# A change to a kernel

A Trainium2 kernel in raw Bass. Each change is traced through the code before it is run; then its result is given, and at the end why.

## The inputs

From the reference program:

~~~python
D_MODEL = 1024
BATCH = 1
SEQ = 256
DEPTH = 1
DEC_BATCH = 1
DEC_SEQ = 512
PAST_LEN = 128
GRID_W = 64
N_HEADS = 16
N_KV_HEADS = 4
HEAD_DIM = 64
ATTN_Q_WIDTH = N_HEADS * HEAD_DIM
ATTN_KV_WIDTH = N_KV_HEADS * HEAD_DIM
ROPE_THETA = 10000.0
Q_BLOCK = 128
SG_WIDTH = 1024
SG_GROUPS = 8
SG_GROUP_DIM = SG_WIDTH // SG_GROUPS
SG_CHUNK = 128
N_BRANCHES = 2
IN_SPLITS = (ATTN_Q_WIDTH,
             ATTN_Q_WIDTH + ATTN_KV_WIDTH,
             ATTN_Q_WIDTH + 2 * ATTN_KV_WIDTH,
             ATTN_Q_WIDTH + 2 * ATTN_KV_WIDTH + 2 * SG_WIDTH)
IN_WIDTH = ATTN_Q_WIDTH + 2 * ATTN_KV_WIDTH + 2 * SG_WIDTH + N_BRANCHES * D_MODEL
N_MEM = 256
XA_HEADS = 4
XA_HEAD_DIM = D_MODEL // XA_HEADS
PEER_HEADS = 8
PEER_N_KEYS = 128
PEER_N_EXPERTS = PEER_N_KEYS * PEER_N_KEYS
PEER_D_KEY = 256
PEER_HALF = PEER_D_KEY // 2
PEER_TOPK = 16
PEER_TOKEN_BLOCK = 128
EPS = 1e-6
kernel_name = 'hybrid_gqa_sgu_peer_encoder'
~~~

The reference program's inputs, by name, type and shape:

~~~text
x_prompt: float32 [1, 256, 1024]
x_sample: float32 [1, 512, 1024]
mem_prompt: float32 [1, 256, 1024]
mem_sample: float32 [1, 256, 1024]
norm_mix_g: float32 [1, 1024]
w_in: float32 [1, 1024, 5632]
q_norm_g: float32 [1, 64]
k_norm_g: float32 [1, 64]
sg_norm_g: float32 [1, 1024]
sg_w: float32 [1, 8, 128, 128]
sg_b: float32 [1, 8, 128]
w_attn_o: float32 [1, 1024, 1024]
w_sg_o: float32 [1, 1024, 1024]
w_out: float32 [1, 1024, 1024]
norm_xa_g: float32 [1, 1024]
norm_mem_g: float32 [1, 1024]
wq_xa: float32 [1, 1024, 1024]
wkv_xa: float32 [1, 1024, 2048]
wo_xa: float32 [1, 1024, 1024]
norm_ffn_g: float32 [1, 1024]
w_peer_q: float32 [1, 1024, 2048]
peer_k1: float32 [1, 8, 128, 128]
peer_k2: float32 [1, 8, 128, 128]
expert_down: float32 [1, 16384, 1024]
expert_up: float32 [1, 16384, 1024]
final_norm_g: float32 [1024]
~~~

## The kernel

This version passes the check below. Parts that the changes do not touch are left out, as marked.

~~~python
from contextlib import ExitStack
import numpy as np
import concourse.bass as bass
from concourse import mybir
F32 = mybir.dt.float32
F32R = mybir.dt.float32r
I32 = mybir.dt.int32
BF16 = mybir.dt.bfloat16
U32 = mybir.dt.uint32
ALU = mybir.AluOpType
ACT = mybir.ActivationFunctionType
AX_X = mybir.AxisListType.X
P = 128
D = 1024
KB = D // P
CH = 512
HK = KB // 2
SAMPLE, PROMPT = 512, 256
SEQS = [(0, SAMPLE // P), (SAMPLE // P, PROMPT // P)]
NT = (SAMPLE + PROMPT) // P
TOK = NT * P
NH, NKV, HD = 16, 4, 64
MEM = 256
XH, XD = 4, 256
NSEQ = 2
NM = NSEQ * MEM // P
G_SG = 8
PH, NK, TOPK = 8, 128, 16
NE = PH * TOPK
EPS = 1e-6
LOWEST = -3.4e38
ND = SAMPLE // P
NG = NT - ND
# ... lines 34 to 36 left out
W_KV, W_Q, W_U, W_VS, W_GA, W_GS = 0, 1, 3, 5, 7, 9
W_AO, W_SO, W_OUT, W_XKV, W_XQ, W_XO, W_PQ, W_END = 11, 13, 15, 17, 21, 23, 25, 29
class Pool:
# ... lines 40 to 44 left out
    def carried(self, name, increments):
        if name not in Pool.shared:
            Pool.shared[name] = [self.sem(name), 0]
        sem, base = Pool.shared[name]
        Pool.shared[name][1] = base + increments
        return sem, base
    def __init__(self, nc, ctx):
        self.nc, self.ctx = nc, ctx
    def sb(self, name, shape, dt=F32):
        return self.ctx.enter_context(self.nc.sbuf_tensor(name, shape, dt))
# ... lines 55 to 88 stand in the diff
    def __init__(self, nc, ctx, tag):
        m = Pool(nc, ctx)
        self.ready = m.sem(f"{tag}_ready")
        self.freed = m.sem(f"{tag}_freed")
# ... lines 93 to 100 left out
def project_tokens(pe, st, h0, nchunks, T, tiles, lin, o, between=None):
    n = len(tiles)
# ... lines 103 to 109 stand in the diff
                for k in range(HK):
                    cols = slice(t * P, (t + 1) * P)
                    kk = half * HK + k
                    last = three(pe, lin[:, i, :], (part(T[0], kk, cols), part(T[1], kk, cols)),
                                 (st.hi[:, h % 2, k, :], st.lo[:, h % 2, k, :]),
                                 start=(kk == 0), stop=(kk == KB - 1))
                if half == 1:
                    last.then_inc(o.ready, 1)
                elif i == n - 1:
# ... lines 119 to 130 stand in the diff
                for k in range(HK):
                    kk = half * HK + k
# ... lines 133 to 139 left out
                elif i == n - 1:
                    last.then_inc(st.used, 1)
                if between is not None:
                    between(c, half, i)
FEATURES = [(cb, 0, True, cb, slice(0, SAMPLE), cb + 1) for cb in range(4)] + [
    (4 + cb // 2, (cb % 2) * PROMPT, cb % 2 == 0, cb, slice(SAMPLE, TOK), 6 if cb < 2 else 8)
    for cb in range(4)]
class Turn:
# ... lines 148 to 158 stand in the diff
                last = pe.transpose(self.lin[:, n % 6, t * P:(t + 1) * P],
                                    self.src[:, t0 + t, k * P:(k + 1) * P], self.ident[:])
            last.then_inc(self.turned, 1)
    def act(self, act):
        for n, (k, t0, nt) in enumerate(self.steps):
            act.wait_ge(self.turned, self.base + n + 1)
            scale = 1.0 if self.gain is None else self.gain[:, k:k + 1]
            act.activation(part(self.T[0], k, slice(t0 * P, (t0 + nt) * P)), self.lin[:, n % 6, 0:nt * P], ACT.Copy,
                           scale=scale).then_inc(self.hi, 1)
    def dve(self, dve):
        for n, (k, t0, nt) in enumerate(self.steps):
            dve.wait_ge(self.hi, self.base + n + 1)
            scale = 1.0 if self.gain is None else self.gain[:, k:k + 1]
            cols = slice(t0 * P, (t0 + nt) * P)
            dve.scalar_tensor_tensor(out=part(self.T[1], k, cols), in0=self.lin[:, n % 6, 0:nt * P], scalar=scale,
                                     in1=part(self.T[0], k, cols).bitcast(F32), op0=ALU.mult,
                                     op1=ALU.subtract).then_inc(self.lo, 1)
    def wait(self, eng):
        eng.wait_ge(self.lo, self.base + len(self.steps))
class Norm:
    def __init__(self, nc, ctx, tag, src, tiles, junk=None):
        m = Pool(nc, ctx)
# ... lines 181 to 222 stand in the diff
        sq = mm.sb("sq", [P, 2, CH])
        hss, hms, hsd, hr = (mm.sb(x, [P, 2, 8]) for x in ("hss", "hms", "hsd", "hr"))
        qn, ra, rb = mm.sb("qn", [P, CH]), mm.sb("ra", [P, CH]), mm.sb("rb", [P, CH])
        STG = 2
        stage = mm.sb("stage", [P, STG, CH])
        x_in = [mm.sem(f"x_in{t}") for t in range(NT)]
        small_in, table_done = mm.sem("small_in"), mm.sem("table_done")
# ... lines 230 to 236 left out
        def wait_odd(eng, h):
            if h >= 2 and h % 2 == 1 and h < st.n:
                eng.wait_ge(o.ready, NT * (h // 2))
        with nc.Block() as block:
            @block.sync
# ... lines 242 to 251 stand in the diff
                for i, n in enumerate(spills):
                    c, t = n // NT, n % NT
                    dst = U if c < 5 else GA if c < 9 else GS
                    pool.wait_ge(o.freed, n + 1)
                    pool.dma_start(dst[t, :, (c + 1) % 2 * CH:((c + 1) % 2 + 1) * CH], stage[:, i % STG, :]).then_inc(
                        spilled[i % STG], 16)
                for i in range(STG):
                    pool.wait_ge(spilled[i], 16 * len(spills[i::STG]))
# ... lines 260 to 267 stand in the diff
                    if n >= 2:
                        pe.wait_ge(copied, n - 1)
                    for b in range(4):
                        last = pe.transpose(tr[:, n % 2, b * P:(b + 1) * P], rope[:, n % 2, b * P:(b + 1) * P], ident[:])
                    last.then_inc(turned, 1)
                def between(c, i):
                    if 1 <= c <= 3:
                        qk_turn((c - 1) * NT + i)
                project_tokens(pe, st, 0, 11, T, range(NT), lin, o, between)
            @block.scalar
            def _(act):
# ... lines 279 to 286 left out
                def copy(n):
                    c, t = n // NT, n % NT
                    act.wait_ge(turned, n + 1)
                    src = tr[:, n % 2, :].rearrange("p (b f) -> p b f", b=4)
                    dst = (kT[:, :, t * P:(t + 1) * P] if c == 0 else
# ... lines 292 to 400 left out
def attention(nc, tag, T, ident, lin, tr, units, heads, outs, width_of, scores_of, scale):
    with ExitStack() as ctx:
# ... lines 403 to 407 left out
        scored, maxed, negated, exped, inverted, normed, turned, copied, valued, out_hi, out_lo = (
            m.sem(f"{tag}_{x}") for x in ("scored", "maxed", "negated", "exped", "inverted", "normed", "turned",
                                          "copied", "valued", "out_hi", "out_lo"))
# ... lines 411 to 415 left out
        with nc.Block() as block:
# ... lines 417 to 479 left out
            def _(dve):
                def norm(u):
# ... lines 482 to 493 left out
                            dve.tensor_tensor(part(T[1], p["block"], cols), tr[:, n % 2, 0:cols.stop - cols.start],
                                              part(T[0], p["block"], cols).bitcast(F32), ALU.subtract).then_inc(out_lo, 1)
# ... lines 496 to 504 left out
def self_attention(nc, T, qT, kT, v_sb, ident, lin, tr):
# ... lines 506 to 509 left out
    def scores_of(u):
        s, h, t = u
        t0 = SEQS[s][0]
        rows = slice(h % 2 * HD, (h % 2 + 1) * HD)
        return [(qT[rows, h // 2, (t0 + t) * P:(t0 + t + 1) * P], kT[rows, kv_of(h), span(s)])]
    outs = [{"head": i, "bank": i // 2, "rows": slice(h % 2 * HD, (h % 2 + 1) * HD), "opens": h % 2 == 0,
             "ends": h % 2 == 1, "block": h // 2, "cols": span(s),
# ... lines 517 to 527 stand in the diff
        side = m.sb("side", [P, RING, CH])
        ug = m.sb("ug", [P, 2, NT, P])
        tmp = m.sb("tmp", [P, CH])
        turn_s = Turn(nc, ctx, "sgt", Y, T, lin, ident, None, NT)
        turn_g = Turn(nc, ctx, "mixt", G, T, lin, ident, None, NT)
        small_in = m.sem("sg_small_in")
        side_in = [m.sem(f"side_in{i}") for i in range(RING)]
        side_used = m.sem("side_used")
        ug_in = [m.sem(f"ug_in{i}") for i in range(2)]
        o, o2, o3 = (Outputs(nc, ctx, x) for x in ("attn_o", "sg_o", "mix_o"))
        sg_ready, sg_done, tmp_done = m.sem("sg_ready"), m.sem("sg_done"), m.sem("sg_tmp")
        NO = 2 * NT
        SGP = [(g, t0, n) for g in range(G_SG) for t0, n in SEQS]
# ... lines 541 to 547 stand in the diff
                    pool.dma_start(dst, src).then_inc(small_in, 16)
                for g in range(2):
                    pool.dma_start(ug[:, g], U[:, :, g * P:(g + 1) * P].rearrange("t p f -> p t f")).then_inc(ug_in[g], 16)
                for n in range(3 * NO):
                    j, c, t = n // NO, n // NT % 2, n % NT
                    if j == 1 and n % NO == 0:
                        for g in range(2, G_SG):
                            pool.wait_ge(sg_done, 2 * g - 2)
                            pool.dma_start(ug[:, g % 2], U[:, :, g * P:(g + 1) * P].rearrange("t p f -> p t f")).then_inc(
                                ug_in[g % 2], 16)
                    if n >= RING:
                        r = n - RING
                        pool.wait_ge((o.freed, side_used, o3.freed)[r // NO], r % NO + 1)
                    src = (GA[t], GS[t], A["x"][t * P:(t + 1) * P, :])[j]
# ... lines 562 to 568 stand in the diff
                for n, (g, t0, nt) in enumerate(SGP):
                    if n >= 6:
                        pe.wait_ge(sg_done, n - 5)
                    pe.matmul(lin[:, n % 6, 0:nt * P], sgw[:, g, :], Y[:, t0:t0 + nt, g * P:(g + 1) * P], start=True,
                              stop=True).then_inc(sg_ready, 1)
# ... lines 574 to 614 stand in the diff
                    dve.tensor_tensor(tmp[:], lin[:, t, :], s, ALU.mult).then_inc(oo.freed, 1)
                    dve.wait_ge(oo.freed, n + 1)
                    dve.tensor_tensor(G[:, t, cols], G[:, t, cols], tmp[:], ALU.add).then_inc(side_used, 1)
                    dve.wait_ge(side_used, n + 1)
                def residual(oo, n, t, cols, s):
                    dve.tensor_tensor(Y[:, t, cols], lin[:, t, :], s, ALU.add).then_inc(oo.freed, 1)
                each(0, o, gated)
                for n, (g, t0, nt) in enumerate(SGP):
                    dve.wait_ge(sg_ready, n + 1)
                    dve.wait_ge(ug_in[g % 2], 16 * (g // 2 + 1))
                    dve.scalar_tensor_tensor(
                        out=Y[:, t0:t0 + nt, g * P:(g + 1) * P], in0=lin[:, n % 6, 0:nt * P].rearrange("p (t f) -> p t f", t=nt),
                        scalar=sgb[:, g:g + 1], in1=ug[:, g % 2, t0:t0 + nt, :], op0=ALU.add, op1=ALU.mult).then_inc(sg_done, 1)
# ... lines 628 to 707 stand in the diff
    qT = G[:].rearrange("p t d -> p (t d)").rearrange("p (b n) -> p b n", b=KB)
    NB = XD // P
    def scores_of(u):
        s, h, t = u
        t += SEQS[s][0]
        return [(qT[:, NB * h + j, t * P:(t + 1) * P], keysT[:, NB * h + j, s * MEM:(s + 1) * MEM]) for j in range(NB)]
    outs = [{"head": i, "bank": NB * i + j, "rows": slice(0, P), "opens": True, "ends": True, "block": NB * h + j,
             "cols": slice(SEQS[s][0] * P, sum(SEQS[s]) * P),
# ... lines 716 to 729 stand in the diff
        place = m.sb("place", [P, TOPK, LOOK], BF16)
        sc = m.sb("sc", [P, 2, 4, NK])
# ... lines 732 to 739 left out
        small_in, chain, place_done = m.sem("rt_small_in"), m.sem("rt_chain"), m.sem("rt_place_done")
        halved, paired, ids_read, parts_ready, parts_read, marked, looked_up, adding = (
            m.sem(f"rt_{x}") for x in ("halved", "paired", "ids_read", "parts_ready", "parts_read", "marked",
                                       "looked_up", "adding"))
        o_x, o_q = Outputs(nc, ctx, "xo"), Outputs(nc, ctx, "pq")
        s_ready, s_copied, s_used, g_shift, g_exp, h_done = (
            m.sem(x) for x in ("s_ready", "s_copied", "s_used", "g_shift", "g_exp", "h_done"))
        NPC = 4
        UNITS = NPC * NT
# ... lines 749 to 761 stand in the diff
                    u = r
                    if u < UNITS:
                        pool.wait_ge(halved, u + 1)
                        v = best[:, u % 2].rearrange("p (h s) a -> p h s a", s=2)
                        pool.tensor_tensor(cand[:, u % 2].rearrange("p h (a b) -> p h a b", a=TOPK),
                                           v[:, :, 0, :].unsqueeze(3).broadcast_to((P, 2, TOPK, TOPK)),
                                           v[:, :, 1, :].unsqueeze(2).broadcast_to((P, 2, TOPK, TOPK)),
                                           ALU.add).then_inc(paired, 1)
# ... lines 770 to 776 left out
                    if 0 <= u < UNITS:
# ... lines 778 to 782 left out
                        for half in (8, 4, 2):
                            sums += 1
                            pool.wait_ge(adding, sums)
                            pool.tensor_tensor(pick[:, u % 2, 0:half], pick[:, u % 2, 0:half], pick[:, u % 2, half:2 * half],
                                               ALU.add).then_inc(adding, 1)
# ... lines 788 to 790 left out
                        x = pick[:, u % 2].rearrange("p a (h s j) -> p a h s j", h=2, s=2)
                        pool.tensor_tensor(E12[:, t, :, 2 * c * TOPK:2 * (c + 1) * TOPK].rearrange("p s (h j) -> p h s j", h=2),
# ... lines 793 to 803 stand in the diff
                    if i >= 2:
                        pe.wait_ge(s_copied, i - 1)
                    for j in range(4):
                        last = pe.matmul(tr[:, i % 2, j * NK:(j + 1) * NK], qT[:, j, t * P:(t + 1) * P],
                                         subk[:, 4 * c + j, :], start=True, stop=True)
                    last.then_inc(s_ready, 1)
# ... lines 810 to 830 stand in the diff
                        act.wait_ge(s_ready, i + 1)
                        if i >= 2:
                            act.wait_ge(s_used, i - 1)
                        act.activation(sc[:, i % 2].rearrange("p j k -> p (j k)"), tr[:, i % 2, :], ACT.Copy).then_inc(
                            s_copied, 1)
# ... lines 836 to 849 stand in the diff
            @block.vector
            def _(dve):
                links = 0
                def link(*instructions):
                    nonlocal links
                    for x in instructions:
# ... lines 856 to 873 stand in the diff
                def pick_experts(r):
# ... lines 875 to 916 left out
                    if 0 <= r - 2 < UNITS:
# ... lines 918 to 923 left out
                        dve.tensor_tensor(pick[:, u % 2], part_b[:, u % 2].unsqueeze(1).broadcast_to((P, TOPK, LOOK)),
                                          place[:], ALU.is_equal).then_inc(marked, 1)
                for c in range(NPC):
# ... lines 927 to 937 stand in the diff
                dve.tensor_copy(gsum[:], g[:, :, 0]).then_inc(chain, 1)
                links += 1
                dve.wait_ge(chain, links)
                dve.tensor_tensor(g, g, gsum[:].unsqueeze(2).broadcast_to((P, NT * PH, TOPK)), ALU.subtract).then_inc(g_shift, 1)
# ... lines 942 to 967 left out
            def _(sp):
                sp.dma_start(keys[:], A["keys"]).then_inc(keys_in, 16)
                with sp.Fori(0, ND) as i:
                    for s in range(2):
                        sp.wait_ge(bank_free, i * QUADS + 4 + 16 * (s + 1))
                        sp.dma_start(WD[bass.ds(i * 2 + s, 1)].rearrange("a p e t -> p (a e t)"),
                                     stage[:, s].rearrange("p e t -> p (e t)")).then_inc(stored[s], 16)
                for s in range(2):
                    sp.wait_ge(stored[s], 16 * ND + 16)
# ... lines 977 to 1054 left out
            def _(dve):
                dve.memset(one[:], 1.0).then_inc(one_set, 1)
                dve.wait_ge(keys_in, 16)
                dve.wait_ge(copied, 3)
                with dve.Fori(0, ND) as i:
                    for q in range(QUADS):
                        dve.wait_ge(bank_ready, i * QUADS + q + 1)
                        for n in range(4):
                            col = i * P + (4 * q + n)
                            last = dve.tensor_scalar(hot1[:, (4 * q + n) % SLOTS, :], keys[:], pairs[:, 0, bass.ds(col, 1)],
                                                     pairs[:, 2, bass.ds(col, 1)], ALU.is_equal, ALU.mult)
                            if n == 0:
                                dve.tensor_scalar(hot2[:, (4 * q) % SLOTS, :], keys[:], pairs[:, 1, bass.ds(col, 1)], None,
                                                  ALU.is_equal)
                        last.then_inc(hot_dve, 1)
def experts(nc, T, Y, H, IDX, GATE, WD, lin, tr, A):
    with ExitStack() as ctx:
# ... lines 1072 to 1085 left out
        d_hid, d_lod, u_hid, u_lod, act_ready, gelued, weighted, c_hid, c_lod, y_ready, y_added = (
            m.sem(f"ex_{x}") for x in ("d_hi", "d_lo", "u_hi", "u_lo", "act_ready", "gelued", "weighted", "c_hi",
                                       "c_lo", "y_ready", "y_added"))
# ... lines 1089 to 1094 left out
        def groups(eng, body):
# ... lines 1096 to 1098 left out
            between = between_halves.get(eng)
# ... lines 1100 to 1105 left out
        with nc.Block() as block:
            @block.sync
            def _(sp):
# ... lines 1109 to 1119 left out
                def body(g, kind, last):
# ... lines 1121 to 1124 left out
                    if not first_group(g):
                        sp.wait_ge(weighted, g * BG)
# ... lines 1127 to 1130 left out
                    load_u(g, 2)
                    load_u(g, 3)
# ... lines 1133 to 1138 stand in the diff
                    for j in range(2):
                        pool.wait_ge(rows_free, g * 16 + 8 * j + 1)
                        pool.tensor_copy(now[:, j, :], IDX[:].rearrange("p s q -> p (s q)")[:, bass.ds(first + 8 * j, 8)]).then_inc(
                            now_done, 1)
                        pool.wait_ge(now_done, g * 2 + j + 1)
                        for k in range(8):
                            pool.wait_ge(rows_free, g * 16 + 8 * j + k + 1)
                            pool.nop(nofuse=True)
                            pool.indirect_dma_start(rows[:, k, :], None, table, bass.IndirectOffsetOnAxis(
                                ap=now[:, j, k:k + 1], axis=0)).then_inc(rows_in[k], 16)
                groups(pool, body)
            @block.tensor
            def _(pe):
                def body(g, kind, last):
                    for b in range(BG):
# ... lines 1154 to 1156 left out
                        for k in range(KB):
                            mm = three(pe, tr[:, b % 2, :], (d_hi[:, b % 2, k, :], d_lo[:, b % 2, k, :]),
# ... lines 1159 to 1162 left out
                    for half in range(2):
                        cols = slice(half * CH, (half + 1) * CH)
                        for b in range(BG):
# ... lines 1166 to 1168 left out
                            for t in range(ND):
# ... lines 1170 to 1172 left out
                                mm = three(pe, lin[:, (4 * half + t) % 6, :], (c_hi[:, b, ts], c_lo[:, b, ts]),
# ... lines 1174 to 1295 left out
def final_norm(nc, Y, A, outs):
    with ExitStack() as ctx:
        m = Pool(nc, ctx)
        norm = Norm(nc, ctx, "final", Y, NT)
        row = m.sb("final_row", [P, D])
# ... lines 1301 to 1303 left out
            def _(sp):
                sp.dma_start(row[:], A["final_row"].broadcast_to((P, D))).then_inc(row_in, 16)
                for t in range(NT):
                    sp.wait_ge(norm.scaled, norm.base + t + 1)
                    out, tt = (outs[0], t) if t < ND else (outs[1], t - ND)
                    sp.dma_start(out[tt * P:(tt + 1) * P, :], Y[:, t, :]).then_inc(stored, 16)
                sp.wait_ge(stored, 16 * NT)
            @block.scalar
            def _(act):
                norm.act(act)
            @block.vector
            def _(dve):
                dve.wait_ge(row_in, 16)
                norm.dve(dve, Y, row)
def layer(nc, A, outs):
    U, GA, GS = (nc.dram_tensor(x, (NT, P, D), F32).ap() for x in ("u_rows", "attn_gate_rows", "sg_gate_rows"))
    WD = nc.dram_tensor("dense_gates", (SAMPLE // WT, P, NK, WT), F32).ap()
    with ExitStack() as ctx:
        Pool.begin(ctx)
        m = Pool(nc, ctx)
        lin = ctx.enter_context(nc.psum_tensor("lin", [P, 6, CH], F32))
        tr = ctx.enter_context(nc.psum_tensor("tr", [P, 2, CH], F32))
        Y = m.sb("Y", [P, NT, D])
        GATE, IDX, H = m.sb("GATE", [P, NT, NE]), m.sb("IDX", [P, NE, NG], I32), m.sb("H", [P, NG, D])
        T_s = m.sb("Ts_hi", [P, KB, SAMPLE], F32R), m.sb("Ts_lo", [P, KB, SAMPLE], F32R)
        with ExitStack() as c0:
            n = Pool(nc, c0)
            ident, E12 = n.sb("ident", [P, P]), n.sb("E12", [P, NT, 2, NE])
            with ExitStack() as c1:
# ... lines 1333 to 1352 stand in the diff
def rope_tables():
    nf = HD // 4
# ... lines 1355 to 1358 left out
    cos = np.concatenate([np.cos(ar), np.cos(ar), np.cos(ac), np.cos(ac)], 1)
# ... lines 1360 to 1363 left out
def kernel(**inputs):
# ... lines 1365 to 1368 left out
    wall = np.concatenate([w_in[2:3], w_in[0:2], w_in[3:]] + [chunks_of(a[x][0]) for x in (
        "w_attn_o", "w_sg_o", "w_out", "wkv_xa", "wq_xa", "wo_xa", "w_peer_q")])
    assert wall.shape[0] == W_END
    cos, sin = rope_tables()
# ... lines 1373 to 1389 left out
    A = {k: nc.dram_tensor(f"in_{k}", v.shape, mybir.dt.from_np(v.dtype), kind="ExternalInput").ap()
         for k, v in arrays.items()}
# ... lines 1392 to 1397 left out
~~~

## The check

Each version is built for the chip and then run in the instruction-level simulator with its race detector on. The run must end, and the outputs must be finite and agree with the reference within bounds. A version can fail by a data race, a semaphore race, a deadlock, NaN or inf, wrong values, a read of memory that it has not written, or a refusal by the build. The simulator fills memory that was never written with NaN and refuses most reads of bytes that still belong to an earlier tile.

## Change 1, to the kernel above

~~~diff
--- before.py
+++ after.py
@@ -55,34 +55,31 @@
     def sem(self, name):
         return Pool.semaphores.enter_context(self.nc.semaphore(name))
 class Stream:
-    def __init__(self, nc, ctx, tag, wall, chunks):
-        self.wall, self.chunks = wall, chunks
-        self.n = 2 * len(chunks)
+    def __init__(self, nc, ctx, wall):
+        self.wall, self.n = wall, 2 * W_END
         m = Pool(nc, ctx)
-        self.raw = m.sb(f"w_raw_{tag}", [P, 2, HK, CH])
-        self.hi = m.sb(f"w_hi_{tag}", [P, 2, HK, CH], F32R)
-        self.lo = m.sb(f"w_lo_{tag}", [P, 2, HK, CH], F32R)
-        self.loaded = [m.carried(f"w_loaded{i}", 0)[0] for i in range(2)]
-        self.hi_done, self.base = m.carried("w_hi_done", self.n)
-        self.lo_done, _ = m.carried("w_lo_done", self.n)
-        self.used, _ = m.carried("w_used", 0)
-    def load(self, sp):
-        for h in range(self.n):
+        self.raw = m.sb("w_raw", [P, 2, HK, CH])
+        self.hi = m.sb("w_hi", [P, 2, HK, CH], F32R)
+        self.lo = m.sb("w_lo", [P, 2, HK, CH], F32R)
+        self.loaded = [m.sem(f"w_loaded{i}") for i in range(2)]
+        self.hi_done, self.lo_done = m.sem("w_hi_done"), m.sem("w_lo_done")
+        self.used = m.sem("w_used")
+    def load(self, sp, first, end):
+        for h in range(first, end):
             if h >= 2:
-                sp.wait_ge(self.lo_done, self.base + h - 1)
-            sp.dma_start(self.raw[:, h % 2], self.wall[self.chunks[h // 2], :, h % 2]).then_inc(
-                self.loaded[h % 2], 16)
+                sp.wait_ge(self.lo_done, h - 1)
+            sp.dma_start(self.raw[:, h % 2], self.wall[h // 2, :, h % 2]).then_inc(self.loaded[h % 2], 16)
     def split_hi(self, act, h):
         if h >= self.n:
             return
-        act.wait_ge(self.loaded[h % 2], 16 * ((self.base + h) // 2 + 1))
+        act.wait_ge(self.loaded[h % 2], 16 * (h // 2 + 1))
         if h >= 2 and h % 2 == 0:
-            act.wait_ge(self.used, (self.base + h) // 2)
+            act.wait_ge(self.used, h // 2)
         act.activation(self.hi[:, h % 2], self.raw[:, h % 2], ACT.Copy).then_inc(self.hi_done, 1)
     def split_lo(self, dve, h):
         if h >= self.n:
             return
-        dve.wait_ge(self.hi_done, self.base + h + 1)
+        dve.wait_ge(self.hi_done, h + 1)
         dve.tensor_tensor(self.lo[:, h % 2], self.raw[:, h % 2], self.hi[:, h % 2].bitcast(F32),
                           ALU.subtract).then_inc(self.lo_done, 1)
 class Outputs:
@@ -103,7 +100,7 @@
     for c in range(nchunks):
         for half in range(2):
             h = h0 + 2 * c + half
-            pe.wait_ge(st.lo_done, st.base + h + 1)
+            pe.wait_ge(st.lo_done, h + 1)
             for i, t in enumerate(tiles):
                 if half == 0 and c > 0:
                     pe.wait_ge(o.freed, n * (c - 1) + i + 1)
@@ -119,12 +116,12 @@
                     last.then_inc(st.used, 1)
                 if half == 0 and between is not None:
                     between(c, i)
-def project_features(pe, st, h0, nchunks, T, groups, lin, o, per, between=None):
+def project_features(pe, st, h0, nchunks, T, groups, lin, o, between=None):
     n = len(groups)
     for c in range(nchunks):
         for half in range(2):
             h = h0 + 2 * c + half
-            pe.wait_ge(st.lo_done, st.base + h + 1)
+            pe.wait_ge(st.lo_done, h + 1)
             for i, (bank, col, first, cb, cols, need) in enumerate(groups):
                 if half == 0 and c > 0:
                     pe.wait_ge(o.freed, n * (c - 1) + need)
@@ -148,11 +145,13 @@
     def __init__(self, nc, ctx, tag, src, T, lin, ident, gain, tiles):
         m = Pool(nc, ctx)
         self.src, self.T, self.lin, self.ident, self.gain = src, T, lin, ident, gain
-        self.steps = [(k, t0, min(4, tiles - t0)) for k in range(KB) for t0 in range(0, tiles, 4)]
+        self.steps = [(k, t0, min(4, tiles - t0)) for t0 in range(0, tiles, 4) for k in range(KB)]
         (self.turned, self.base), (self.hi, _), (self.lo, _) = (
             m.carried(x, len(self.steps)) for x in ("turned", "turn_hi", "turn_lo"))
-    def pe(self, pe):
+    def pe(self, pe, before=None):
         for n, (k, t0, nt) in enumerate(self.steps):
+            if before is not None:
+                before(n, t0 + nt)
             if n >= 6:
                 pe.wait_ge(self.lo, self.base + n - 5)
             for t in range(nt):
@@ -181,42 +180,47 @@
         self.src, self.tiles = src, tiles
         self.junk = m.sb(f"{tag}_squares", [P, D])[:] if junk is None else junk
         self.ss, self.ms, self.sd, self.rstd = (m.sb(f"{tag}_{x}", [P, tiles]) for x in ("ss", "ms", "sd", "rstd"))
-        (self.summed, self.base), (self.scaled, _) = (m.carried(f"norm_{x}", tiles) for x in ("summed", "scaled"))
-        (self.meaned, self.use), (self.rooted, _), (self.inverted, _) = (
-            m.carried(f"norm_{x}", 1) for x in ("meaned", "rooted", "inverted"))
+        (self.summed, self.base), (self.meaned, _), (self.rooted, _), (self.inverted, _), (self.scaled, _) = (
+            m.carried(f"norm_{x}", tiles) for x in ("summed", "meaned", "rooted", "inverted", "scaled"))
     def act(self, act, before=None):
-        for t in range(self.tiles):
-            if before is not None:
-                before(t)
+        for t in range(self.tiles + 1):
+            if t < self.tiles:
+                if before is not None:
+                    before(t)
+                if t > 0:
+                    act.wait_ge(self.summed, self.base + t)
+                act.activation(self.junk, self.src[:, t, :], ACT.Square,
+                               accum_out=self.ss[:, t:t + 1]).then_inc(self.summed, 1)
             if t > 0:
-                act.wait_ge(self.summed, self.base + t)
-            act.activation(self.junk, self.src[:, t, :], ACT.Square,
-                           accum_out=self.ss[:, t:t + 1]).then_inc(self.summed, 1)
-        act.wait_ge(self.meaned, self.use + 1)
-        act.activation(self.sd[:], self.ms[:], ACT.Sqrt).then_inc(self.rooted, 1)
-    def dve(self, dve, dst, row=None):
-        dve.wait_ge(self.summed, self.base + self.tiles)
-        dve.tensor_scalar(self.ms[:], self.ss[:], 1.0 / D, EPS, ALU.mult, ALU.add).then_inc(self.meaned, 1)
-        dve.wait_ge(self.rooted, self.use + 1)
-        dve.reciprocal(self.rstd[:], self.sd[:]).then_inc(self.inverted, 1)
-        dve.wait_ge(self.inverted, self.use + 1)
-        for t in range(self.tiles):
+                act.wait_ge(self.meaned, self.base + t)
+                act.activation(self.sd[:, t - 1:t], self.ms[:, t - 1:t], ACT.Sqrt).then_inc(self.rooted, 1)
+    def step(self, dve, t, dst, row=None):
+        if t < self.tiles:
+            dve.wait_ge(self.summed, self.base + t + 1)
+            dve.tensor_scalar(self.ms[:, t:t + 1], self.ss[:, t:t + 1], 1.0 / D, EPS, ALU.mult, ALU.add).then_inc(
+                self.meaned, 1)
+        if t > 0:
+            t -= 1
+            dve.wait_ge(self.rooted, self.base + t + 1)
+            dve.reciprocal(self.rstd[:, t:t + 1], self.sd[:, t:t + 1]).then_inc(self.inverted, 1)
+            dve.wait_ge(self.inverted, self.base + t + 1)
             if row is None:
                 dve.tensor_scalar(dst[:, t, :], self.src[:, t, :], self.rstd[:, t:t + 1], None,
                                   ALU.mult).then_inc(self.scaled, 1)
             else:
                 dve.scalar_tensor_tensor(out=dst[:, t, :], in0=self.src[:, t, :], scalar=self.rstd[:, t:t + 1],
                                          in1=row[:], op0=ALU.mult, op1=ALU.mult).then_inc(self.scaled, 1)
+    def dve(self, dve, dst, row=None):
+        for t in range(self.tiles + 1):
+            self.step(dve, t, dst, row)
     def wait(self, eng):
         eng.wait_ge(self.scaled, self.base + self.tiles)
-def mixer_inputs(nc, m, T, Y, qT, kT, v_sb, lin, tr, A, U, GA, GS, ident):
+def mixer_inputs(nc, st, T, Y, qT, kT, v_sb, lin, tr, A, U, GA, GS, ident, gains):
     with ExitStack() as ctx:
         mm = Pool(nc, ctx)
-        st = Stream(nc, ctx, "in", A["wall"], list(range(W_KV, W_AO)))
         rope = mm.sb("rope", [P, 2, CH])
         norm = Norm(nc, ctx, "mix", Y, NT, rope[:].rearrange("p a b -> p (a b)"))
-        gains = mm.sb("mix_gain", [P, KB])
-        turn = Turn(nc, ctx, "mix", Y, T, lin, ident, gains, NT)
+        turn = Turn(nc, ctx, "mix", Y, T, lin, ident, gains[:, 0, :], NT)
         cos, sin = mm.sb("cos", [P, 4, HD]), mm.sb("sin", [P, 4, HD])
         qg, kg = mm.sb("qg", [P, HD]), mm.sb("kg", [P, HD])
         gcos, gsin = mm.sb("gcos", [P, 2, 4, HD]), mm.sb("gsin", [P, 2, 4, HD])
@@ -242,10 +246,10 @@
             def _(sp):
                 for t in range(NT):
                     sp.dma_start(Y[:, t, :], A["x"][t * P:(t + 1) * P, :]).then_inc(x_in[t], 16)
-                st.load(sp)
+                st.load(sp, 0, 2 * W_AO + 2)
             @block.gpsimd
             def _(pool):
-                for dst, src in ((ident[:], A["ident"]), (gains[:], A["gains"][:, 0, :]), (cos[:], A["cos"]),
+                for dst, src in ((ident[:], A["ident"]), (gains[:], A["gains"]), (cos[:], A["cos"]),
                                  (sin[:], A["sin"]), (qg[:], A["qg"].broadcast_to((P, HD))),
                                  (kg[:], A["kg"].broadcast_to((P, HD)))):
                     pool.dma_start(dst, src).then_inc(small_in, 16)
@@ -260,8 +264,7 @@
             @block.tensor
             def _(pe):
                 pe.wait_ge(small_in, 96)
-                norm.wait(pe)
-                turn.pe(pe)
+                turn.pe(pe, lambda n, end: pe.wait_ge(norm.scaled, norm.base + end))
                 turn.wait(pe)
                 def qk_turn(n):
                     pe.wait_ge(roped, n + 1)
@@ -517,11 +520,13 @@
              "values": [v_sb[:, t, kv_of(h) * HD:(kv_of(h) + 1) * HD] for t in range(SEQS[s][0], sum(SEQS[s]))]}
             for i, (s, h) in enumerate(heads)]
     attention(nc, "att", T, ident, lin, tr, units, heads, outs, lambda u: SEQS[u[0]][1] * P, scores_of, HD ** -0.5)
-def mixer_outputs(nc, T, Y, G, lin, A, U, GA, GS, ident):
+def mixer_outputs(nc, st, T, Y, G, lin, A, U, GA, GS, ident):
     with ExitStack() as ctx:
         m = Pool(nc, ctx)
-        st = Stream(nc, ctx, "out", A["wall"], list(range(W_AO, W_XKV)))
         norm = Norm(nc, ctx, "sg", Y, NT)
+        M = G[:, 0:NM, :]
+        norm_m = Norm(nc, ctx, "mem", M, NM, norm.junk)
+        m_in = [m.sem(f"m_in{t}") for t in range(NM)]
         sgn = m.sb("sg_gain", [P, D])
         sgw, sgb = m.sb("sgw", [P, G_SG, P]), m.sb("sgb", [P, G_SG])
         RING = 3
@@ -541,7 +546,11 @@
         with nc.Block() as block:
             @block.sync
             def _(sp):
-                st.load(sp)
+                st.load(sp, 2 * W_AO + 2, 2 * W_OUT + 2)
+                turn_g.wait(sp)
+                for t in range(NM):
+                    sp.dma_start(M[:, t, :], A["mem"][t * P:(t + 1) * P, :]).then_inc(m_in[t], 16)
+                st.load(sp, 2 * W_OUT + 2, 2 * W_XKV + 2)
             @block.gpsimd
             def _(pool):
                 for dst, src in ((sgn[:], A["sg_gain"].broadcast_to((P, D))), (sgw[:], A["sgw"]), (sgb[:], A["sgb"])):
@@ -562,7 +571,7 @@
                     pool.dma_start(side[:, n % RING, :], src[:, c * CH:(c + 1) * CH]).then_inc(side_in[n % RING], 16)
             @block.tensor
             def _(pe):
-                project_tokens(pe, st, 0, 2, T, range(NT), lin, o)
+                project_tokens(pe, st, 2 * W_AO, 2, T, range(NT), lin, o)
                 norm.wait(pe)
                 pe.wait_ge(small_in, 48)
                 pe.wait_ge(o.freed, NO)
@@ -574,41 +583,44 @@
                 pe.wait_ge(sg_done, len(SGP))
                 turn_s.pe(pe)
                 turn_s.wait(pe)
-                project_tokens(pe, st, 4, 2, T, range(NT), lin, o2)
-                pe.wait_ge(o2.freed, NO)
-                turn_g.pe(pe)
+                project_tokens(pe, st, 2 * W_SO, 2, T, range(NT), lin, o2)
+                def summed(n, end):
+                    pe.wait_ge(side_used, NT + end)
+                    if n < NT:
+                        pe.wait_ge(o2.freed, NT + n + 1)
+                turn_g.pe(pe, summed)
                 turn_g.wait(pe)
-                project_tokens(pe, st, 8, 2, T, range(NT), lin, o3)
+                project_tokens(pe, st, 2 * W_OUT, 2, T, range(NT), lin, o3)
             @block.scalar
             def _(act):
-                st.split_hi(act, 0)
-                st.split_hi(act, 1)
                 norm.act(act)
                 for j, oo in enumerate((o, o2, o3)):
                     if j == 1:
                         turn_s.act(act)
                     if j == 2:
                         turn_g.act(act)
+                        act.wait_ge(norm.summed, norm.base + NT)
+                        norm_m.act(act, before=lambda t: act.wait_ge(m_in[t], 16))
                     for c in range(2):
-                        st.split_hi(act, 4 * j + 2 * c + 2)
+                        h = 2 * W_AO + 4 * j + 2 * c
+                        st.split_hi(act, h + 2)
                         act.wait_ge(oo.ready, NT * (c + 1))
-                        st.split_hi(act, 4 * j + 2 * c + 3)
+                        st.split_hi(act, h + 3)
             @block.vector
             def _(dve):
-                st.split_lo(dve, 0)
-                st.split_lo(dve, 1)
                 dve.wait_ge(small_in, 48)
                 norm.dve(dve, Y, sgn)
                 def each(j, oo, use):
                     for c in range(2):
-                        st.split_lo(dve, 4 * j + 2 * c + 2)
+                        h = 2 * W_AO + 4 * j + 2 * c
+                        st.split_lo(dve, h + 2)
                         for t in range(NT):
                             n = c * NT + t
                             dve.wait_ge(oo.ready, n + 1)
                             s = NO * j + n
                             dve.wait_ge(side_in[s % RING], 16 * (s // RING + 1))
                             use(oo, n, t, slice(c * CH, (c + 1) * CH), side[:, s % RING, :])
-                        st.split_lo(dve, 4 * j + 2 * c + 3)
+                        st.split_lo(dve, h + 3)
                 def gated(oo, n, t, cols, s):
                     dve.tensor_tensor(G[:, t, cols], lin[:, t, :], s, ALU.mult).then_inc(oo.freed, 1)
                 def added(oo, n, t, cols, s):
@@ -628,80 +640,64 @@
                 turn_s.dve(dve)
                 each(1, o2, added)
                 turn_g.dve(dve)
+                norm_m.dve(dve, M)
                 each(2, o3, residual)
-def cross_inputs(nc, T, Y, G, keysT, vals, lin, A, ident):
+def cross_inputs(nc, st, T, Y, G, keysT, vals, lin, A, ident, gains):
     with ExitStack() as ctx:
         m = Pool(nc, ctx)
-        st = Stream(nc, ctx, "xin", A["wall"], list(range(W_XKV, W_XO)))
         M = G[:, 0:NM, :]
-        norm_m, norm_x = Norm(nc, ctx, "mem", M, NM), Norm(nc, ctx, "xa", Y, NT)
-        gains = m.sb("xa_gains", [P, 2, KB])
-        turn_m = Turn(nc, ctx, "memt", M, T, lin, ident, gains[:, 1, :], NM)
-        turn_x = Turn(nc, ctx, "xat", G, T, lin, ident, gains[:, 0, :], NT)
+        norm_x = Norm(nc, ctx, "xa", Y, NT)
+        turn_m = Turn(nc, ctx, "memt", M, T, lin, ident, gains[:, 2, :], NM)
+        turn_x = Turn(nc, ctx, "xat", G, T, lin, ident, gains[:, 1, :], NT)
         qT = G[:].rearrange("p t d -> p (t d)").rearrange("p (b n) -> p b n", b=KB)
-        small_in = m.sem("xa_small_in")
-        m_in = [m.sem(f"m_in{t}") for t in range(NM)]
+        H0 = 2 * W_XKV
         o_k, o_v, o_q = (Outputs(nc, ctx, x) for x in ("xk", "xv", "xq"))
         MEMS = [(cb, 0, True, cb, slice(0, NM * P), cb + 1) for cb in range(4)]
         with nc.Block() as block:
             @block.sync
             def _(sp):
-                for t in range(NM):
-                    sp.dma_start(M[:, t, :], A["mem"][t * P:(t + 1) * P, :]).then_inc(m_in[t], 16)
-                st.load(sp)
-            @block.gpsimd
-            def _(pool):
-                pool.dma_start(gains[:], A["gains"][:, 1:3, :]).then_inc(small_in, 16)
+                st.load(sp, H0 + 2, 2 * W_XO + 2)
             @block.tensor
             def _(pe):
-                norm_m.wait(pe)
                 turn_m.pe(pe)
                 turn_m.wait(pe)
-                project_features(pe, st, 0, 2, T, MEMS, lin, o_k, None)
+                project_features(pe, st, H0, 2, T, MEMS, lin, o_k)
                 pe.wait_ge(o_k.freed, 8)
-                project_tokens(pe, st, 4, 2, T, range(NM), lin, o_v)
+                project_tokens(pe, st, H0 + 4, 2, T, range(NM), lin, o_v)
                 pe.wait_ge(o_v.freed, 2 * NM)
                 norm_x.wait(pe)
                 turn_x.pe(pe)
                 turn_x.wait(pe)
-                project_features(pe, st, 8, 2, T, FEATURES, lin, o_q, None)
+                project_features(pe, st, H0 + 8, 2, T, FEATURES, lin, o_q)
             @block.scalar
             def _(act):
-                norm_m.act(act, before=lambda t: act.wait_ge(m_in[t], 16))
-                st.split_hi(act, 0)
-                st.split_hi(act, 1)
-                act.wait_ge(small_in, 16)
                 turn_m.act(act)
+                norm_x.act(act)
                 for c in range(4):
                     o = o_k if c < 2 else o_v
-                    st.split_hi(act, 2 * c + 2)
+                    st.split_hi(act, H0 + 2 * c + 2)
                     for i in range(4):
                         act.wait_ge(o.ready, 4 * (c % 2) + i + 1)
                         dst = keysT[:, 4 * c + i, :] if c < 2 else vals[:, i, (c - 2) * CH:(c - 1) * CH]
                         act.activation(dst, lin[:, i, :], ACT.Copy).then_inc(o.freed, 1)
-                    st.split_hi(act, 2 * c + 3)
-                norm_x.act(act)
+                    st.split_hi(act, H0 + 2 * c + 3)
                 turn_x.act(act)
                 for c in range(2):
-                    st.split_hi(act, 10 + 2 * c)
+                    st.split_hi(act, H0 + 10 + 2 * c)
                     for bank, col, _, cb, cols, need in FEATURES:
                         act.wait_ge(o_q.ready, 8 * c + need)
                         act.activation(qT[:, 4 * c + cb, cols], lin[:, bank, col:col + cols.stop - cols.start],
                                        ACT.Copy).then_inc(o_q.freed, 1)
-                    st.split_hi(act, 11 + 2 * c)
+                    st.split_hi(act, H0 + 11 + 2 * c)
             @block.vector
             def _(dve):
-                norm_m.dve(dve, M)
-                st.split_lo(dve, 0)
-                st.split_lo(dve, 1)
-                dve.wait_ge(small_in, 16)
                 turn_m.dve(dve)
+                norm_x.dve(dve, G)
                 for h in range(2, 10):
-                    st.split_lo(dve, h)
-                norm_x.dve(dve, G)
+                    st.split_lo(dve, H0 + h)
                 turn_x.dve(dve)
-                for h in range(10, 12):
-                    st.split_lo(dve, h)
+                for h in range(10, 14):
+                    st.split_lo(dve, H0 + h)
 def cross_attention(nc, T, G, keysT, vals, ident, lin, tr):
     heads = [(s, h) for s in range(NSEQ) for h in range(XH)]
     units = [(s, h, t) for s, h in heads for t in range(SEQS[s][1])]
@@ -716,14 +712,14 @@
              "values": [vals[:, s * (MEM // P) + kb, (NB * h + j) * P:(NB * h + j + 1) * P] for kb in range(MEM // P)]}
             for i, (s, h) in enumerate(heads) for j in range(NB)]
     attention(nc, "xatt", T, ident, lin, tr, units, heads, outs, lambda u: MEM, scores_of, XD ** -0.5)
-def routing(nc, T, Y, G, H, E12, GATE, IDX, lin, tr, A, ident):
+def routing(nc, st, T, Y, G, H, E12, GATE, IDX, lin, tr, A, ident, gains):
     with ExitStack() as ctx:
         m = Pool(nc, ctx)
-        st = Stream(nc, ctx, "rt", A["wall"], list(range(W_XO, W_END)))
+        H0 = 2 * W_XO
         qT = m.sb("peer_qT", [P, 4, TOK])
         norm = Norm(nc, ctx, "ffn", Y, NT, qT[:].rearrange("p a b -> p (a b)")[:, 0:D])
-        gains, row = m.sb("ffn_gains", [P, KB]), m.sb("ffn_row", [P, D])
-        turn = Turn(nc, ctx, "ffnt", G, T, lin, ident, gains, NT)
+        row = m.sb("ffn_row", [P, D])
+        turn = Turn(nc, ctx, "ffnt", G, T, lin, ident, gains[:, 3, :], NT)
         subk = m.sb("subk", [P, 2 * PH, NK])
         iota = m.sb("iota", [P, TOPK])
         LOOK = 2 * 2 * TOPK
@@ -749,13 +745,13 @@
         with nc.Block() as block:
             @block.sync
             def _(sp):
-                st.load(sp)
+                st.load(sp, H0 + 2, 2 * W_END)
             @block.gpsimd
             def _(pool):
-                for dst, src in ((gains[:], A["gains"][:, 3, :]), (row[:], A["ffn_row"].broadcast_to((P, D))),
+                for dst, src in ((row[:], A["ffn_row"].broadcast_to((P, D))),
                                  (subk[:], A["subk"]), (iota[:], A["iota"])):
                     pool.dma_start(dst, src).then_inc(small_in, 16)
-                pool.wait_ge(small_in, 64)
+                pool.wait_ge(small_in, 48)
                 pool.tensor_copy(place[:], iota[:].unsqueeze(2).broadcast_to((P, TOPK, LOOK))).then_inc(place_done, 1)
                 sums = 0
                 for r in range(UNITS + 2):
@@ -793,11 +789,14 @@
                                            x[:, 0], x[:, 1], ALU.add).then_inc(looked_up, 1)
             @block.tensor
             def _(pe):
-                project_tokens(pe, st, 0, 2, T, range(NT), lin, o_x)
-                norm.wait(pe)
-                turn.pe(pe)
+                project_tokens(pe, st, H0, 2, T, range(NT), lin, o_x)
+                def normed(n, end):
+                    pe.wait_ge(norm.scaled, norm.base + end)
+                    if n < NT:
+                        pe.wait_ge(o_x.freed, NT + n + 1)
+                turn.pe(pe, normed)
                 turn.wait(pe)
-                pe.wait_ge(small_in, 64)
+                pe.wait_ge(small_in, 48)
                 def scores(c, t):
                     i = c * NT + t
                     pe.wait_ge(o_q.freed, 8 * (c + 1))
@@ -810,21 +809,18 @@
                 def between(c, half, i):
                     if c >= 1 and half == 0 and i < NT:
                         scores(c - 1, i)
-                project_features(pe, st, 4, NPC, T, FEATURES, lin, o_q, None, between)
+                project_features(pe, st, H0 + 4, NPC, T, FEATURES, lin, o_q, between)
                 for t in range(NT):
                     scores(NPC - 1, t)
             @block.scalar
             def _(act):
-                st.split_hi(act, 0)
-                st.split_hi(act, 1)
-                for c in range(2):
-                    st.split_hi(act, 2 * c + 2)
-                    act.wait_ge(o_x.ready, NT * (c + 1))
-                    st.split_hi(act, 2 * c + 3)
-                act.wait_ge(o_x.freed, 2 * NT)
-                norm.act(act)
-                act.wait_ge(small_in, 64)
+                st.split_hi(act, H0 + 2)
+                act.wait_ge(o_x.ready, NT)
+                st.split_hi(act, H0 + 3)
+                st.split_hi(act, H0 + 4)
+                norm.act(act, before=lambda t: act.wait_ge(o_x.freed, NT + t + 1))
                 turn.act(act)
+                st.split_hi(act, H0 + 5)
                 def copy(c):
                     for t in range(NT):
                         i = c * NT + t
@@ -836,14 +832,14 @@
                 for c in range(NPC):
                     if c >= 1:
                         copy(c - 1)
-                    st.split_hi(act, 6 + 2 * c)
+                    st.split_hi(act, H0 + 6 + 2 * c)
                     for bank, col, _, cb, cols, need in FEATURES:
                         act.wait_ge(o_q.ready, 8 * c + need)
                         if c >= 1:
                             act.wait_ge(s_ready, NT * c)
                         act.activation(qT[:, cb, cols], lin[:, bank, col:col + cols.stop - cols.start],
                                        ACT.Copy).then_inc(o_q.freed, 1)
-                    st.split_hi(act, 7 + 2 * c)
+                    st.split_hi(act, H0 + 7 + 2 * c)
                 copy(NPC - 1)
                 act.wait_ge(g_shift, 1)
                 act.activation(GATE[:], GATE[:], ACT.Exp).then_inc(g_exp, 1)
@@ -856,18 +852,21 @@
                         x.then_inc(chain, 1)
                         links += 1
                     dve.wait_ge(chain, links)
-                st.split_lo(dve, 0)
-                st.split_lo(dve, 1)
                 for c in range(2):
-                    st.split_lo(dve, 2 * c + 2)
+                    st.split_lo(dve, H0 + 2 * c + 2)
                     for t in range(NT):
                         dve.wait_ge(o_x.ready, NT * c + t + 1)
                         cols = slice(c * CH, (c + 1) * CH)
                         dve.tensor_tensor(Y[:, t, cols], lin[:, t, :], Y[:, t, cols], ALU.add).then_inc(o_x.freed, 1)
-                    st.split_lo(dve, 2 * c + 3)
-                norm.dve(dve, G)
-                dve.wait_ge(small_in, 64)
+                        if c == 1 and t >= 1:
+                            norm.step(dve, t - 1, G)
+                    if c == 0:
+                        st.split_lo(dve, H0 + 3)
+                norm.step(dve, NT - 1, G)
+                norm.step(dve, NT, G)
                 turn.dve(dve)
+                st.split_lo(dve, H0 + 5)
+                dve.wait_ge(small_in, 48)
                 for q in range(NG):
                     last = dve.tensor_tensor(H[:, q, :], G[:, ND + q, :], row[:], ALU.mult)
                 last.then_inc(h_done, 1)
@@ -927,11 +926,11 @@
                     if c >= 1:
                         for t in range(NT - 2):
                             pick_experts((c - 1) * NT + t)
-                    st.split_lo(dve, 6 + 2 * c)
+                    st.split_lo(dve, H0 + 6 + 2 * c)
                     if c >= 1:
                         for t in range(NT - 2, NT):
                             pick_experts((c - 1) * NT + t)
-                    st.split_lo(dve, 7 + 2 * c)
+                    st.split_lo(dve, H0 + 7 + 2 * c)
                 for r in range((NPC - 1) * NT, UNITS + 2):
                     pick_experts(r)
                 g = GATE[:].rearrange("p t (h j) -> p (t h) j", j=TOPK)
@@ -1133,6 +1132,7 @@
                 groups(sp, body)
             @block.gpsimd
             def _(pool):
+                pool.wait_ge(d_lod, 2)
                 def body(g, kind, last):
                     table = A["down"] if kind == "down" else A["up"]
                     first = g * 16 if kind == "down" else g * 16 - NE * NG
@@ -1333,20 +1333,22 @@
                 n = Pool(nc, c1)
                 T_p = n.sb("Tp_hi", [P, KB, PROMPT], F32R), n.sb("Tp_lo", [P, KB, PROMPT], F32R)
                 T = (T_s[0], T_p[0]), (T_s[1], T_p[1])
+                gains = n.sb("gains", [P, 4, KB])
+                st = Stream(nc, c1, A["wall"])
                 G = n.sb("G", [P, NT, D])
                 with ExitStack() as c2:
                     k = Pool(nc, c2)
                     qT = G[:].rearrange("p t d -> p (t d)").rearrange("p (b n) -> p b n", b=KB)
                     kT, v_sb = k.sb("kT", [P, NKV, TOK]), k.sb("v_sb", [P, NT, NKV * HD])
-                    mixer_inputs(nc, m, T, Y, qT, kT, v_sb, lin, tr, A, U, GA, GS, ident)
+                    mixer_inputs(nc, st, T, Y, qT, kT, v_sb, lin, tr, A, U, GA, GS, ident, gains)
                     self_attention(nc, T, qT, kT, v_sb, ident, lin, tr)
-                mixer_outputs(nc, T, Y, G, lin, A, U, GA, GS, ident)
+                mixer_outputs(nc, st, T, Y, G, lin, A, U, GA, GS, ident)
                 with ExitStack() as c2:
                     k = Pool(nc, c2)
                     keysT, vals = k.sb("keysT", [P, KB, NM * P]), k.sb("vals", [P, NM, D])
-                    cross_inputs(nc, T, Y, G, keysT, vals, lin, A, ident)
+                    cross_inputs(nc, st, T, Y, G, keysT, vals, lin, A, ident, gains)
                     cross_attention(nc, T, G, keysT, vals, ident, lin, tr)
-                routing(nc, T, Y, G, H, E12, GATE, IDX, lin, tr, A, ident)
+                routing(nc, st, T, Y, G, H, E12, GATE, IDX, lin, tr, A, ident, gains)
             dense_gates(nc, E12, GATE, WD, lin, tr, A, ident)
         experts(nc, T, Y, H, IDX, GATE, WD, lin, tr, A)
         final_norm(nc, Y, A, outs)
~~~

### Trace

1. The diff, hunk by hunk.
- `Stream`: one object, `n = 58`, global half index `h`, ranged `load(sp, first, end)`; the `base` terms go.
- `project_*`: waits lose `st.base`; the features form loses `per`.
- `Turn`: steps ordered by `t0` first; `pe` gets a `before` hook.
- `Norm`: mean, root and reciprocal per tile; all five semaphores carried by `tiles`.
- `mixer_inputs`: shared `gains`, loads 0..23, hooked transposes.
- `mixer_outputs`: loads 24..31, memory rows, then 32..35; `norm_m` on `M = G[:, 0:4]`; hook `summed`.
- `cross_inputs`: memory load and norm removed; `norm_x` moved ahead of the projections.
- `routing`: `small_in` 64 becomes 48, norm steps enter the add loop, split order changes.
- `experts`: Pool gains `wait_ge(d_lod, 2)`.
- `layer`: `gains` and `st` live in `c1`.

2. Stream coverage. W_AO=11, W_SO=13, W_OUT=15, W_XKV=17, W_XO=23, W_END=29. The loads are [0,24), [24,32), [32,36), [36,48), [48,58), with no gap. Output splits: j=0 gives 24..27, j=1 gives 28..31, j=2 gives 32..35. Cross has H0=34: ACT splits 36..43 and then 44..47, and DVE covers `H0+2..H0+13`, the same. Routing has H0=46: 48, 49, 50, 51, then 52..57; `h=58` returns at the guard. Each half is split once, provided the first stage splits 0..23. Its calls are left out. The printed `wait_odd` admits h=23 now, waiting for `o.ready` 6*11=66, exactly the stage's total.

3. Can two DMAs share one `loaded` semaphore in flight? Load h waits `lo_done >= h-1`, so h-2 was split first. For h=48, 47 is needed and 48 have been split before routing. One DMA per parity is in flight, and 16*(h//2+1) is an exact count.

4. Can a split overwrite weights still read? `used` rises once per chunk, on half 0. Even h=50 waits for 25, reached after chunk 24, whose half 0 is h=48. Odd h=49 waits for `o_x.ready` 6, which ends chunk 23. Odd h=51 comes after `norm.act`, whose last hook is `o_x.freed >= 12`; DVE frees that only after h=49's matmuls signalled. DVE's low splits follow `hi_done`. All three are ordered.

5. `Norm`, first trip: ACT squares tile 0, then tile 1, then waits meaned base+1. DVE `step(0)` needs summed base+1; `step(1)` needs summed base+2, writes ms[1], then waits rooted base+1. No cycle. Last trip t=6: ACT takes the root of column 5, and DVE finishes tile 5. In-place output is safe, since rooted t+1 follows meaned t+1, which follows the square. Constructors run in use order: mix, sg, mem, xa, ffn, final, so the bases match.

6. `Turn` with 6 tiles: n=0..7 are k=0..7 on tiles 0..3, and n=8..15 on tiles 4..5. The first eight wait scaled base+4, the rest base+6. Bank n%6 is reused after `lo` base+n-5. Each column range is 0:512 or 512:768, the two T tiles. `gains[:, j, :]` gives `[P, 8]`, and indices 0, 2, 1, 3 match the former slices of `A["gains"]`. The DMA count at `small_in` stays six, 96. Later readers follow the first block.

7. Does `turn_g` start on unfinished G or occupied banks? `side_used >= 6+4` covers both halves of tiles 0..3, because the c=0 adds gave the first six counts. Step n=0 needs `o2.freed` 7, tile 0 of c=1, which used bank 0; n=5 needs 12. From n=6 the `lo` wait takes over. T is overwritten only after `turned`, which PE signals after the earlier matmuls; the Trainium skill's TensorE page says matmuls complete in program order. Closed.

8. The memory DMA overwrites G rows that PE transposes. SP runs `turn_g.wait(sp)` first: all `lo` steps follow all `hi`, which follow all transposes. ACT waits each `m_in[t]`, and DVE reads through `summed`. The shared junk tile is ordered by `summed >= norm.base + NT`. Does SP's halt here starve weights? PE's third projection starts with 30 and 31, loaded before the halt and split in j=1. Halves 32 and 33 load after it, and nothing in the halt depends on them.

9. In `cross_inputs`, the removed `norm_m.wait(pe)` is covered by the previous block, where DVE finishes `norm_m.dve(dve, M)`. `norm_x.dve` now writes G while `turn_m` reads rows 0..3? DVE has passed every `turn_m` `hi` wait, so all transposes are finished. The early norm needs nothing from PE, so no cycle forms before the splits.

10. Routing, c=1: DVE adds tile t, incrementing to 6+t+1, then runs `step(t-1)`. For t=1, summed base+1 needs ACT's hook `freed >= 7`, already met. For t=2, rooted base+1 follows the square of tile 1, whose hook needs 8, met. The same wait orders DVE's Y write before its own scaled read. `split_lo(H0+4)` needs `used` 25 from h=48, whose low part and c=0 frees precede it. PE step n<6 waits freed 6+n+1. Three small DMAs give 48. `split_lo(H0+5)` follows the turn, and PE reads it only afterwards. The junk view of `peer_qT` is written again by ACT long after, behind `o_q.ready`.

11. Pool's wait for `d_lod` 2 could block if the second increment depended on gathered rows. The incrementing DVE lines are left out; the printed Pool and PE lines show no such cycle.

12. Space, bytes per partition. Y, GATE, IDX, H make 36864; T_s 32768; ident and E12 6656; T_p 16384; gains 128; stream 49152; G 24576: 166528. With kT and v_sb it is 184960. `mixer_inputs` adds about 25.4 KB: rope 4096, cos/sin 2048, qg/kg 512, gcos/gsin 4096, sq 4096, qn/ra/rb 6144, stage 4096, statistics about 352, giving 210400 against about 212,800; growth here is only 96. Outputs need about 193.3 KB. Cross holds 166528+32768=199296, plus 4096 and statistics. The attention calls now hold 49152 more than before, leaving about 27,900 and 13,500 for their tiles. Those tile shapes are left out, so that sum cannot be formed and stays the main uncertainty.

13. Forecast: no printed line yields a race or cycle. The riskiest new access is the memory DMA into G, closed by `turn_g.wait(sp)`. What remains is attention's unseen space and the unseen `d_lod` increments. A pass is the likelier result.

Verdict before the run: it passes the check (chance of passing: 75 in 100).

### Result

The version passed the check.

## Why change 1 passed

A near version deadlocked:

~~~text
DeadlockException: Deadlock detected!
simulate(): machine quiescent with 6 timeline(s) still parked — deadlock:
  Core 0: DVE waits for ACT, ACT waits for SP, SP waits for DVE.
  The program has branches, so an instruction said to be still to come may never run.
  Core 0: DVE is stuck at I-6941 (TensorTensor, kernel.py:83): w_hi_done (Sem102) is 30 and must be >= 31. ACT I-6669 (Activation, kernel.py:78) would add 1, but comes 1 instruction after I-6668, where ACT is stuck; 27 more instructions would add to it.
[cut]
~~~

From that version to this one:

~~~diff
--- before.py
+++ after.py
@@ -547,9 +547,9 @@
             @block.sync
             def _(sp):
-                st.load(sp, 2 * W_AO + 2, 2 * W_SO + 4)
+                st.load(sp, 2 * W_AO + 2, 2 * W_OUT + 2)
                 turn_g.wait(sp)
                 for t in range(NM):
                     sp.dma_start(M[:, t, :], A["mem"][t * P:(t + 1) * P, :]).then_inc(m_in[t], 16)
-                st.load(sp, 2 * W_SO + 4, 2 * W_XKV + 2)
+                st.load(sp, 2 * W_OUT + 2, 2 * W_XKV + 2)
             @block.gpsimd
             def _(pool):
~~~

The fragile place is SP's halt in `mixer_outputs`: `turn_g.wait(sp)` needs every low-part step of `turn_g`. DVE reaches `turn_g.dve(dve)` only after `each(1, o2, added)`. For j = 1, c = 1, that loop has h = 22 + 4 + 2 = 28 and splits halves 30 and 31, so both must be loaded before the halt. `st.load(sp, 2 * W_AO + 2, 2 * W_OUT + 2)` covers 24..31 and does that. Load 31 needs `lo_done` 30, given by halves 0..29, so the loads do not block on the halt.

The near version ended that load at `2 * W_SO + 4` = 30. SP entered the halt with half 30 unloaded. The message fits: DVE is stuck with `w_hi_done` at 30, needing 31, which is `split_lo` of half 30. ACT sits one instruction before its `split_hi` of half 30, likely at the wait on `loaded[0]`. SP waits for DVE's `turn_g` steps.

Halves 32..35 can follow the halt, because ACT and DVE split them only after their `turn_g` parts. The halt itself keeps the memory rows from overwriting G while PE transposes it. A version without it was not run. The rule is from the code: SP issues in program order, so whatever the awaited engine needs first must be issued before the wait. The message confirms it.

On a chip. No chip run of this version is shown, and a pass in the simulator leaves that open.

The trace in hindsight. The forecast was right. Step 8 decided it: it asked whether SP's halt starves the weights and found 30 and 31 "loaded before the halt and split in j=1", the property the near version lacked. Step 12 is false in "hold 49152 more than before": the shared `gains` adds 128 bytes there too, so the growth is 49280. Its totals 184960 and 199296 include those bytes and stand. The pass settles step 12's doubt about attention's left-out tiles and step 11's doubt about the left-out increments of `d_lod`, as far as the build and simulator go. Both had rested on lines not printed, as did step 2's assumption that the first stage splits 0..23.

To carry over. When a DMA queue that streams weights gains a wait on another engine's later work, list every load that this engine and its feeders consume before that work, and check that the last of them is issued ahead of the wait.
